# A change to a kernel

A Trainium2 kernel in raw Bass. Each change is traced through the code before it is run; then its result is given, and at the end why.

## The inputs

From the reference program:

~~~python
D_MODEL = 1024
BATCH = 1
SEQ = 256
DEPTH = 2
GRID_W = 64
Q_BLOCK = 128
HEAD_DIM = 64
ROPE_THETA = 10000.0
EPS = 1e-6
NEG_INF = -1e30
A_HEADS = 8
A_KV_HEADS = 2
B_HEADS = 8
B_BRANCHES = ((128, 1), (512, 4), (2048, 16))
NUM_BUCKETS = 32
REL_MAX_DISTANCE = 1024
C_HEADS = 16
C_Q_RANK = 256
C_KV_RANK = 128
C_NOPE_DIM = 64
C_ROPE_DIM = 32
C_V_DIM = 64
D_FF = 4 * D_MODEL
A_Q_W = A_HEADS * HEAD_DIM
A_KV_W = A_KV_HEADS * HEAD_DIM
B_W = B_HEADS * HEAD_DIM
AB_IN_W = A_Q_W + 2 * A_KV_W + 3 * B_W
AB_OUT_IN = A_Q_W + B_W
C_DOWN_W = C_Q_RANK + C_KV_RANK + C_ROPE_DIM
C_QK_DIM = C_NOPE_DIM + C_ROPE_DIM
C_OUT_IN = C_HEADS * C_V_DIM
N_EVEN = (DEPTH + 1) // 2
N_ODD = DEPTH // 2
N_MIXERS = 4
RMS_EPS = 1e-6
D_FF_2 = ((8 * D_MODEL // 3 + 255) // 256) * 256
DA_HEAD_DIM = 64
DA_HEADS = D_MODEL // (2 * DA_HEAD_DIM)
DA_QBLOCK = 128
RT_HEADS = 4
RT_KEY_DIM = D_MODEL // RT_HEADS
RT_VAL_DIM = 2 * RT_KEY_DIM
RT_CHUNK = 128
SG_WIDTH = 3 * D_MODEL
SG_GROUPS = 8
def setup_inputs(seed=0):
    out = dict(first_inputs(seed))
    for name, value in second_inputs(seed + 1).items():
        if name != "x":
            out[name + "_2"] = value
    return out
def setup_inputs(seed=0):
    import zlib
    import numpy as np
    out = dict(_drawn_inputs(seed))
    spreads = {}
    factors = {'norm_mix_g': 4.603,
     'a_q_norm_g': 8.0,
     'a_k_norm_g': 8.0,
     'c_q_norm_g': 8.0,
     'c_kv_norm_g': 4.633,
     'ffn1_norm_2': 3.913,
     'ffn2_norm_2': 5.488,
     'da_q_gain_2': 7.313,
     'da_k_gain_2': 7.709,
     'da_subln_2': 10.739,
     'rt_subln_2': 58.045}
    for name, (base, spread) in spreads.items():
        noise = np.random.default_rng([zlib.crc32(name.encode()), seed]).standard_normal(out[name].shape)
        drawn = base * np.exp(spread * noise) if base else spread * noise
        out[name] = __import__('jax').numpy.asarray(drawn.astype(out[name].dtype))
    for name, factor in factors.items():
        out[name] = (out[name] * factor).astype(out[name].dtype)
    return out
~~~

## The kernel

This version passes the check below. Parts that the changes do not touch are left out, as marked.

~~~python
from contextlib import ExitStack
import math
import numpy as np
import concourse.bass as bass
from concourse import mybir
F32 = mybir.dt.float32
F32R = mybir.dt.float32r
BF16 = mybir.dt.bfloat16
ALU = mybir.AluOpType
ACT = mybir.ActivationFunctionType
AX_X = mybir.AxisListType.X
P = 128
# ... lines 13 to 16 left out
SLAB = 2048
IN_W = SLAB // KC
OUT_K = SLAB // D
RAW = 6
SPLIT = 3
# ... lines 22 to 24 left out
HD = 64
A_HEADS, B_HEADS, C_HEADS, DA_HEADS, RT_HEADS = 8, 8, 16, 8, 4
C_NOPE, C_ROPE, C_RANK = 64, 32, 256
# ... lines 28 to 44 left out
FIRST = {}
# ... lines 46 to 85 left out
C_ALL = C_DEC + RT_HEADS * TB * T
KR_TAB = 4 * T + T + P
G_AQ, G_AK, G_CQ, G_CKV, G_DQ, G_DK, G_SUB, G_RT = 0, 1, 2, 4, 5, 6, 7, 8
G_ALL = G_RT + RT_HEADS * RT_DV // P
def after(static, i, step):
    return static if i is None else i * step + static
def program(nc, weights, x, gains, columns, consts, rel_bias, lam, rope_gain, scratch, out):
    with ExitStack() as ctx:
# ... lines 94 to 97 left out
        raw = sb("raw", [P, RAW, SLAB])
        whi = sb("whi", [P, SPLIT, SLAB], F32R)
        wlo = sb("wlo", [P, SPLIT, SLAB], F32R)
# ... lines 101 to 138 left out
        decay = tabs[:, 0:RT_HEADS * TB * T].rearrange("p (h n) -> p h n", h=RT_HEADS)
# ... lines 140 to 142 left out
        raw_loaded = [sem(f"raw_loaded{k}") for k in range(RAW)]
        hi_ready = sem("hi_ready")
        lo_ready = sem("lo_ready")
# ... lines 146 to 165 left out
        def S(name):
            if name not in SEMS:
                SEMS[name] = sem(name)
            return SEMS[name]
        def W(part, n, k, lo, hi, width=IN_W):
            return part[:, n % SPLIT, k * width + lo:k * width + hi]
        def first_high(act, part):
            half = slice(part * SLAB // 2, (part + 1) * SLAB // 2)
            if part == 0:
                act.wait_ge(S("first_half"), 16)
            else:
                act.wait_ge(raw_loaded[0], 16)
            nc.scalar.copy(whi[:, 0, half], raw[:, 0, half]).then_inc(S("first_half") if part == 0 else hi_ready, 1)
        def first_low(dve, part):
            half = slice(part * SLAB // 2, (part + 1) * SLAB // 2)
            if part == 0:
                dve.wait_ge(S("first_half"), 17)
            else:
                dve.wait_ge(hi_ready, 1)
            nc.vector.tensor_tensor(wlo[:, 0, half], raw[:, 0, half], whi[:, 0, half].bitcast(F32),
                                    ALU.subtract).then_inc(S("first_half") if part == 0 else lo_ready, 1)
        def split_high(act, m, i=None):
            act.wait_ge(raw_loaded[m % RAW], after(16 * (m // RAW + 1), i, 16))
            if m >= SPLIT:
                act.wait_ge(slab_used, after(m - SPLIT + 1, i, RAW))
            nc.scalar.copy(whi[:, m % SPLIT, :], raw[:, m % RAW, :]).then_inc(hi_ready, 1)
        def split_low(dve, m, i=None):
            dve.wait_ge(hi_ready, after(m + 1, i, RAW))
            nc.vector.tensor_tensor(wlo[:, m % SPLIT, :], raw[:, m % RAW, :],
                                    whi[:, m % SPLIT, :].bitcast(F32),
                                    ALU.subtract).then_inc(lo_ready, 1)
        def split_low_half(dve, m, part):
            if part == 0:
                dve.wait_ge(hi_ready, m + 1)
            half = slice(part * SLAB // 2, (part + 1) * SLAB // 2)
# ... lines 201 to 206 stand in the diff
            return nc.tensor.matmul(out_ap, sl, mh, start=False, stop=last)
        def project_features(n, bank, blocks=(0, 1)):
            for j in blocks:
                for k in range(KC):
                    mm = three(bank[:, j * T:(j + 1) * T],
                               W(whi, n, k, j * P, (j + 1) * P), W(wlo, n, k, j * P, (j + 1) * P),
                               xh[:, k, :], xl[:, k, :], k == 0, k == KC - 1)
            return mm
        def high_side(n, bank, j):
            for k in range(KC):
                for side in (xh, xl):
                    nc.tensor.matmul(bank[:, j * T:(j + 1) * T], W(whi, n, k, j * P, (j + 1) * P), side[:, k, :],
                                     start=k == 0 and side is xh, stop=False)
        def low_side(n, bank, j):
            for k in range(KC):
                mm = nc.tensor.matmul(bank[:, j * T:(j + 1) * T], W(wlo, n, k, j * P, (j + 1) * P), xh[:, k, :],
                                      start=False, stop=k == KC - 1)
            return mm
        def project_wide(n, banks, blocks=(0, 1)):
            for j in blocks:
                bank = banks[j]
                for k0 in range(0, KC, 2):
                    for k in (k0, k0 + 1):
                        mm = nc.tensor.matmul(bank, W(whi, n, k, j * P, (j + 1) * P),
                                              xhl[:, k, :, :].rearrange("p a n -> p (a n)"), start=k == 0, stop=False)
                    for k in (k0, k0 + 1):
                        mm = nc.tensor.matmul(bank[:, 0:T], W(wlo, n, k, j * P, (j + 1) * P), xh[:, k, :],
                                              start=False, stop=k == KC - 1)
            return mm
        def project_tokens(n, bank, lo=0, hi=IN_W, blocks=range(TB)):
            w = hi - lo
            for t in blocks:
                for k in range(KC):
                    mm = three(bank[:, t * w:(t + 1) * w],
                               xh[:, k, t * P:(t + 1) * P], xl[:, k, t * P:(t + 1) * P],
                               W(whi, n, k, lo, hi), W(wlo, n, k, lo, hi), k == 0, k == KC - 1)
            return mm
        def project_out(n, fh, fl, first=False, last=False, blocks=range(TB), halves=range(2),
                        rows=range(OUT_K)):
            for t in blocks:
                for k in rows:
                    for half in halves:
                        sl = slice(half * 512, half * 512 + 512)
                        mm = three(accs[:, 2 * t + half, :],
                                   fh(k)[:, t * P:(t + 1) * P], fl(k)[:, t * P:(t + 1) * P],
                                   W(whi, n, k, sl.start, sl.stop, D),
                                   W(wlo, n, k, sl.start, sl.stop, D),
                                   first and k == 0, last and k == OUT_K - 1)
            return mm
        def last_slabs(pe, n, f0, f1, q, ready=None, between=None, begun=False):
            if not begun:
                pe.wait_ge(lo_ready, n + 1)
# ... lines 259 to 262 left out
            pe.wait_ge(lo_ready, n + 2)
# ... lines 264 to 278 left out
        def first_tokens(pe, n, q, bank):
            def part(t, first, low):
                for k in range(first, first + 4):
# ... lines 282 to 285 left out
                    else:
                        nc.tensor.matmul(dst, xh[:, k, t * P:(t + 1) * P], W(whi, n, k, 0, T), start=k == 0,
                                         stop=False)
                        nc.tensor.matmul(dst, xh[:, k, t * P:(t + 1) * P], W(wlo, n, k, 0, T), start=False,
                                         stop=False)
                return mm if low else None
            pe.wait_ge(lo_ready, n + 1)
# ... lines 293 to 309 left out
        def first_block(pe, bank):
            def part(t, first, sides):
                for k in range(first, first + 4):
                    act, weight = (xl if sides == "lh" else xh), (wlo if sides == "hl" else whi)
# ... lines 314 to 331 left out
            pe.wait_ge(lo_ready, 1)
# ... lines 333 to 340 left out
        def second_slab(pe, n, bank):
            for t in range(TB):
# ... lines 343 to 347 left out
                pe.wait_ge(lo_ready, n + 1)
                for k in range(KC):
                    mm = nc.tensor.matmul(dst, xh[:, k, t * P:(t + 1) * P], W(wlo, n, k, 0, T), start=False,
                                          stop=k == KC - 1)
            return mm
        def first_wide(pe, n, q):
            def part(first, low):
                for j in range(2):
                    bank = accs[:, j, 0:T]
                    for k in range(first, first + 4):
# ... lines 358 to 360 left out
                        else:
                            nc.tensor.matmul(bank, W(whi, n, k, j * P, (j + 1) * P), xh[:, k, :],
                                             start=k == 0, stop=False)
                            nc.tensor.matmul(bank, W(wlo, n, k, j * P, (j + 1) * P), xh[:, k, :],
                                             start=False, stop=False)
                return mm if low else None
            pe.wait_ge(lo_ready, n + 1)
# ... lines 368 to 377 left out
            pe.wait_ge(lo_ready, n + 2)
# ... lines 379 to 426 left out
        def first_side(act, parts):
            for b in parts:
                t, c0 = b // 2, 4 * (b % 2)
                act.wait_ge(turned, b + 1)
                for c in range(4):
                    ins = nc.scalar.activation(xh[:, c0 + c, t * P:(t + 1) * P], up[b][:, c * P:(c + 1) * P],
                                               ACT.Copy, scale=first_cols[:, c0 + c:c0 + c + 1])
# ... lines 434 to 451 left out
        def raw_scalar(act, q, s, n):
            if q == 0:
# ... lines 454 to 459 left out
                split_high(act, n + 1)
                for t in range(TB):
                    act.wait_ge(x_loaded[t], 16)
                act.sem_inc(h_ready, len(PIECES))
# ... lines 464 to 470 left out
            split_high(act, n + 1)
# ... lines 472 to 496 left out
        def half_bias(dve, s):
            dve.wait_ge(sum_ready, tick(s, 1))
            nc.vector.tensor_scalar(half_sum[:, :], ssq[:, 1:2], 1.0 / D, EPS, ALU.mult, ALU.add
                                    ).then_inc(half_ready, 1)
        def raw_stats(dve, s):
            half_bias(dve, s)
            dve.wait_ge(sum_ready, tick(s, 2))
            nc.vector.tensor_scalar(mean_eps[:, s % 2, 0:1], ssq[:, 0:1], 1.0 / D, EPS, ALU.mult, ALU.add
                                    ).then_inc(half_ready, 1)
            dve.wait_ge(half_ready, STATS[s] + 2)
            nc.vector.scalar_tensor_tensor(mean_eps[:, s % 2, 1:2], ssq[:, 2:3], 1.0 / D, half_sum[:, :],
                                           ALU.mult, ALU.add).then_inc(half_ready, 1)
        def final_stats(dve):
# ... lines 510 to 515 left out
            nc.vector.scalar_tensor_tensor(half_sum[:, :], final_ssq[:, 1:2], 1.0 / D, final_eps[:, 1:2],
                                           ALU.mult, ALU.add).then_inc(half_ready, 1)
            nc.vector.scalar_tensor_tensor(mean_eps[:, second, 0:1], final_ssq[:, 0:1], 1.0 / D, final_eps[:, 0:1],
                                           ALU.mult, ALU.add).then_inc(half_ready, 1)
            dve.wait_ge(half_ready, STATS[FINAL_Q + 1] + 2)
            nc.vector.scalar_tensor_tensor(mean_eps[:, second, 1:2], final_ssq[:, 2:3], 1.0 / D, half_sum[:, :],
                                           ALU.mult, ALU.add).then_inc(half_ready, 1)
# ... lines 523 to 547 left out
        def norm_vector(dve, q, s, n, u=None, factor=1.0):
            if q == 0:
# ... lines 550 to 555 left out
                dve.sem_inc(xn_ready, len(PIECES))
                split_low(dve, n + 1)
                raw_stats(dve, s)
                return
            split_low(dve, n)
# ... lines 561 to 572 left out
            if q in TOKEN_Q:
                split_low(dve, n + 1)
                take_low(dve, q, (3,))
            else:
                take_low(dve, q, (3,))
                split_low(dve, n + 1)
# ... lines 579 to 583 left out
        def add_piece(dve, u, p, n, factor):
# ... lines 585 to 594 left out
            if u in SCALED:
                dve.wait_ge(S("scale_ready"), SCALES.index(SCALED[u]) + 1)
                factor = scale_out[:, SCALED[u] % 2, t:t + 1]
            nc.vector.scalar_tensor_tensor(
                h[:, t, lo:hi], accs[:, 2 * t + lo // 512:2 * t + hi // 512, :].rearrange("p a n -> p (a n)"),
                factor, h[:, t, lo:hi], ALU.mult, ALU.add).then_inc(h_ready, 1)
# ... lines 601 to 613 left out
        def feed(name, kind):
# ... lines 615 to 623 left out
            return order, ins, RAW // (ins + 1)
        def run_feed(eng, name, kind, step):
            order, ins, per = feed(name, kind)
            turns = (len(order) - 4) // RAW
            for s in order[:2]:
                step(eng, name, kind, s, None, per)
            with eng.Fori(0, turns) as i:
                for s in order[2:2 + RAW]:
                    step(eng, name, kind, s, i, per)
            for s in order[2 + turns * RAW:]:
                step(eng, name, kind, s, None, per)
        def run_feed_tensor(pe, name, kind, q, q_next):
# ... lines 636 to 639 left out
            turns = (len(order) - 4) // RAW
            for s in order[2:2 + RAW]:
                feed_tensor(pe, name, kind, s, None, per)
            with pe.Fori(1, turns) as i:
                for s in order[2:2 + RAW]:
                    feed_tensor(pe, name, kind, s, i, per)
            for s in order[2 + turns * RAW:-2]:
# ... lines 647 to 659 left out
        def feed_tensor(pe, name, kind, s, i, per):
            what, g, j, n = s
            pe.wait_ge(lo_ready, after(n + 1, i, RAW))
# ... lines 663 to 678 left out
        def feed_scalar(act, name, kind, s, i, per):
            what, g, j, n = s
            if ahead(n, name, kind, 1):
                split_high(act, n + 2, i)
# ... lines 683 to 690 left out
            if kind == "mlp":
                act.wait_ge(slab_used, after(n + 1, i, RAW))
                nc.scalar.copy(flat2(slot), first_parts if begin else sum_parts(g == 1)[1]).then_inc(S("feed_side"), 1)
            elif j == 0:
                act.wait_ge(slab_used, after(n + 1, i, RAW))
                nc.scalar.copy(flat2(slot), first_parts if begin else sum_parts(0)[1]).then_inc(S("feed_side"), 1)
            else:
                act.wait_ge(S("feed_sum"), after(SUMS[name] + 3 * g + 2, i, 3 * per))
                nc.scalar.activation(slot, slot, ACT.Silu).then_inc(S("feed_act"), 1)
                act.wait_ge(slab_used, after(n + 1, i, RAW))
# ... lines 701 to 705 left out
        def feed_vector(dve, name, kind, s, i, per):
            what, g, j, n = s
            if ahead(n, name, kind, 2):
                split_low(dve, n + 2, i)
# ... lines 710 to 717 left out
            def whole(part, second):
                if begin:
                    dve.sem_inc(S("feed_sum"), 1)
                else:
                    nc.vector.tensor_tensor(flat2(part), sum_parts(second)[0], flat2(part), ALU.add
# ... lines 723 to 780 left out
        def kind_bank(kind):
            s = KINDS.index(kind)
# ... lines 783 to 798 left out
        def ab_tensor(pe):
            def piece(s, j):
                n = n_ab + s
                if j == 0:
                    if s in (3, 4):
                        pe.wait_ge(hi_ready, n + 1)
                    else:
                        pe.wait_ge(lo_ready, n + 1)
# ... lines 807 to 815 left out
                if s in (3, 4) and j == 0:
                    high_side(n, ab_bank(s), 0)
                    pe.wait_ge(lo_ready, n + 1)
# ... lines 819 to 855 left out
            def turn(u):
# ... lines 857 to 889 left out
            pe.wait_ge(lo_ready, n_ab + 3)
# ... lines 891 to 898 left out
            turn(0)
            for c in range(1, 6):
                scores(c)
                turn(2 * c - 1)
# ... lines 903 to 907 left out
                turn(2 * c)
            scores(6)
            turn(11)
            pe.wait_ge(lo_ready, n_abo + 1)
# ... lines 912 to 917 left out
            turn(12)
            scores(7)
            turn(13)
            pe.wait_ge(lo_ready, n_abo + 2)
# ... lines 922 to 924 left out
            turn(14)
            out_piece(1, blocks=(1,), halves=(0,))
            turn(15)
# ... lines 928 to 932 left out
        def ab_scalar(act):
            def high(s):
                split_high(act, n_ab + s)
# ... lines 936 to 941 left out
            def root(i):
                act.wait_ge(S("ab_sums"), i + 1)
                act.wait_ge(S("scale_ready"), SCALES.index("ab_eps") + 1)
                g = GROUPS[KINDS[i]]
                for t in range(TB):
                    ins = nc.scalar.activation(std8[:, i % 2, g * t:g * t + g], sums8[:, i % 2, g * t:g * t + g],
                                               ACT.Sqrt, bias=eps_ab[:, t:t + 1], scale=1.0 / HD)
# ... lines 949 to 953 left out
            def v_copy(s, dst, lo):
                act.wait_ge(slab_used, n_ab + s + 1)
                act.wait_ge(rstd_ready, ROOTS[0] + 1)
                for t in range(TB):
                    ins = nc.scalar.activation(dst[:, t, :], ab_bank(s)[:, t * T + lo:(t + 1) * T], ACT.Copy,
                                               scale=rstd[:, t:t + 1])
                ins.then_inc(S("ab_v"), 1)
            def exps(u):
# ... lines 962 to 964 left out
                for b in range(TB):
                    dst = prob4[:, u % 4, b * T:(b + 1) * T]
                    src = dst if u >= A_HEADS else head_bank(u)[:, b * T:(b + 1) * T]
                    nc.scalar.activation(dst, src, ACT.Exp, bias=nmx[:, u % 4, b:b + 1], scale=HD ** -0.5,
# ... lines 969 to 1017 left out
        def ab_vector(dve):
            def low(s):
                split_low(dve, n_ab + s)
            def sums(i):
# ... lines 1022 to 1024 left out
                nc.vector.tensor_reduce(sums8[:, i % 2, 0:TB * g],
                                        square_tok[:, 0:TB * g * HD].rearrange("p (g n) -> p g n", n=HD),
                                        AX_X, ALU.add).then_inc(S("ab_sums"), 1)
            def normed(i):
# ... lines 1029 to 1034 left out
                scale = rstd8[:, i % 2, 0:TB * g].rearrange("p (t h) -> p t h", t=TB).unsqueeze(3).broadcast_to(
                    [P, TB, g, HD])
                nc.vector.tensor_tensor(unit, by_head(kind_bank(kind)), scale, ALU.mult).then_inc(S("ab_normed"), 1)
            def roped(i):
# ... lines 1039 to 1055 left out
                nc.vector.tensor_tensor(flat, flat, flat_cross, ALU.add).then_inc(S("ab_roped"), 1)
# ... lines 1057 to 1064 left out
            def front(u):
# ... lines 1066 to 1070 left out
                else:
# ... lines 1072 to 1075 left out
                    for b in range(TB):
                        nc.vector.tensor_tensor_reduce(
                            prob4[:, u % 4, b * T:(b + 1) * T], head_bank(u)[:, b * T:(b + 1) * T],
                            toep[:, i, (1 - b) * P:(1 - b) * P + T], 1.0, -3.0e38, ALU.add, ALU.max,
# ... lines 1080 to 1115 left out
            for c in range(1, 8):
                front(2 * c)
                front(2 * c + 1)
                if c == 1:
                    dve.wait_ge(S("rope_ready"), 7)
                    nc.vector.tensor_tensor(roped_tok, roped_tok, cross_tok, ALU.add).then_inc(S("ab_roped"), 1)
                if c in (1, 2, 4, 5):
                    plain((1, 2, 4, 5).index(c))
# ... lines 1124 to 1134 left out
        def table_vector(dve):
            dve.wait_ge(S("rel_table"), 1)
            nc.vector.scalar_tensor_tensor(tab_sb[:, :], up[3][:, :], 8.0, cnt_sb[:, :],
                                           ALU.mult, ALU.add).then_inc(S("rel_sum"), 1)
# ... lines 1139 to 1153 left out
        def c_tensor(pe):
# ... lines 1155 to 1160 left out
            def queries(w, bank):
                n = n_c + (2 if w < 4 else 4)
                for m in range(2):
                    j = 2 * (w % 4) + m
                    for k in range(2):
                        mm = three(bank[:, m * T:(m + 1) * T], W(whi, n, k, j * P, (j + 1) * P, D),
                                   W(wlo, n, k, j * P, (j + 1) * P, D), cqh[:, k, :], cql[:, k, :], k == 0, k == 1)
                return mm
            def keys(w, bank):
                n = n_c + 3
                for m in range(2):
                    j = 2 * w + m
                    mm = three(bank[:, m * T:(m + 1) * T], whi[:, n % SPLIT, j * P:(j + 1) * P],
                               wlo[:, n % SPLIT, j * P:(j + 1) * P], ckh, ckl, True, True)
                return mm
            def vals(t, hf, bank):
                n = n_c + 3
                sl = slice(1024 + hf * 512, 1536 + hf * 512)
                return three(bank, ckh[:, t * P:(t + 1) * P], ckl[:, t * P:(t + 1) * P],
                             whi[:, n % SPLIT, sl], wlo[:, n % SPLIT, sl], True, True)
# ... lines 1181 to 1193 left out
            def turn(u):
# ... lines 1195 to 1219 left out
            pe.wait_ge(lo_ready, n_c + 2)
# ... lines 1221 to 1224 left out
            pe.wait_ge(lo_ready, n_c + 3)
# ... lines 1226 to 1233 left out
            pe.wait_ge(lo_ready, n_c + 4)
# ... lines 1235 to 1248 left out
            turn(0)
            scores(1)
            turn(1)
            pe.wait_ge(S("c_low_half"), 1)
            pe.wait_ge(lo_ready, n_c + 5)
# ... lines 1254 to 1256 left out
            turn(2)
            scores(2)
            turn(3)
# ... lines 1260 to 1263 left out
            turn(4)
            scores(3)
            turn(5)
# ... lines 1267 to 1272 left out
            turn(6)
            scores(4)
            turn(7)
            pe.wait_ge(S("c_low_half"), 2)
            pe.wait_ge(lo_ready, n_co + 1)
# ... lines 1278 to 1283 left out
            turn(8)
            scores(5)
            turn(9)
# ... lines 1287 to 1290 left out
            turn(10)
            scores(6)
            turn(11)
            pe.wait_ge(lo_ready, n_co + 2)
# ... lines 1295 to 1298 left out
            turn(12)
            scores(7)
            turn(13)
# ... lines 1302 to 1304 left out
            turn(14)
            pe.wait_ge(lo_ready, n_co + 3)
            pe.wait_ge(S("att_o_low"), C_BASE // 2 + 6)
            out_piece(2, 0, 0)
            turn(15)
# ... lines 1310 to 1314 left out
        def c_scalar(act):
            def gained(dst, src, column):
                return nc.scalar.activation(dst, src, ACT.Copy, scale=cols[:, column:column + 1])
            def root(i):
                act.wait_ge(S("c_sq"), i + 1)
                for t in range(TB):
                    ins = nc.scalar.activation(std8[:, i, t:t + 1], c_sums[:, i, t:t + 1], ACT.Sqrt,
                                               bias=eps_ab[:, t:t + 1], scale=1.0 / (C_RANK if i else P))
# ... lines 1323 to 1335 left out
            def exps(u):
# ... lines 1337 to 1339 left out
                for b in range(TB):
                    nc.scalar.activation(prob4[:, u % 4, b * T:(b + 1) * T], head_bank(u)[:, b * T:(b + 1) * T],
                                         ACT.Exp, bias=nmx[:, u % 4, b:b + 1], scale=scale_c[:, b:b + 1],
# ... lines 1343 to 1350 left out
            split_high(act, n_c + 2)
# ... lines 1352 to 1354 left out
            split_high(act, n_c + 3)
# ... lines 1356 to 1364 left out
            act.wait_ge(S("scale_ready"), SCALES.index("c_eps") + 1)
            root(0)
            split_high(act, n_c + 4)
# ... lines 1368 to 1395 left out
            split_high(act, n_co)
# ... lines 1397 to 1402 left out
            split_high(act, n_co + 1)
            for c in range(4, 8):
# ... lines 1405 to 1409 left out
                if c in (4, 6):
                    split_high(act, n_co + c // 2)
            turned_copy(15)
            o_high(7)
            split_high(act, n_co + 4)
# ... lines 1415 to 1423 left out
        def c_vector(dve):
# ... lines 1425 to 1463 left out
            split_low(dve, n_c + 2)
# ... lines 1465 to 1470 left out
            split_low(dve, n_c + 3)
# ... lines 1472 to 1477 left out
            for t in range(TB):
                cos_part, sin_part = (kr_terms[:, t, k * C_ROPE:(k + 1) * C_ROPE].unsqueeze(1).broadcast_to(
                    [P, 4, C_ROPE]) for k in range(2))
                nc.vector.tensor_tensor(ckv_tok[:, t, P:T].rearrange("p (r n) -> p r n", r=4), cos_part, sin_part,
                                        ALU.add)
# ... lines 1483 to 1537 left out
            split_low(dve, n_co + 1)
            for c in range(5, 8):
# ... lines 1540 to 1544 left out
                if c != 6:
                    split_low(dve, n_co + (2 if c == 5 else 3))
# ... lines 1547 to 1586 left out
        def da_tensor(pe):
            def qk_part(p, part, t):
                s = 3 * p + part
                if t == 0:
                    pe.wait_ge(lo_ready, n_d + s + 1)
# ... lines 1592 to 1596 left out
                for k in range(4):
                    mm = three(qk_rows(t), xh[:, 4 * part + k, t * P:(t + 1) * P],
                               xl[:, 4 * part + k, t * P:(t + 1) * P],
                               W(whi, n_d + s, k, 0, 512, 512), W(wlo, n_d + s, k, 0, 512, 512),
# ... lines 1601 to 1605 left out
            def v_part(p, t):
                s = 3 * p + 2
                if t == 0:
                    pe.wait_ge(lo_ready, n_d + s + 1)
# ... lines 1610 to 1704 left out
            pe.wait_ge(lo_ready, n_do + 1)
# ... lines 1706 to 1715 left out
            pe.wait_ge(lo_ready, n_do + 2)
# ... lines 1717 to 1727 left out
        def da_scalar(act):
            def high(s):
                split_high(act, n_d + s)
            def v_copy(p):
# ... lines 1732 to 1735 left out
                for t in range(TB):
                    ins = nc.scalar.activation(vd[:, p % 2, t, :], v_bank[:, t * T:(t + 1) * T], ACT.Copy,
                                               scale=rstd[:, t:t + 1])
# ... lines 1739 to 1747 left out
            def root(p, t):
                act.wait_ge(S("d_sums"), 2 * p + t + 1)
                act.wait_ge(S("scale_ready"), SCALES.index("eps") + 1)
                nc.scalar.activation(std8[:, t, :], ssum8[:, t, :], ACT.Sqrt, bias=eps_raw[:, t:t + 1],
                                     scale=1.0 / HD).then_inc(S("d_std"), 1)
            def take(kind, p):
                act.wait_ge(S("d_qk_turned"), qk(kind, p) + 1)
                g = G_DQ if kind == "q" else G_DK
                nc.scalar.activation(qkd[kind][:, 2 * (p % 2):2 * (p % 2) + 2, :].rearrange("p c n -> p (c n)"),
                                     qk_bank[kind], ACT.Copy, scale=cols[:, g:g + 1]).then_inc(S("d_taken"), 1)
            def exps(u):
                act.wait_ge(S("d_neg_max"), u + 1)
                for m in range(2):
                    for b in range(TB):
                        piece = probd[:, u % 2, m, span(b)]
                        at = 2 * (u % 2) + m
                        nc.scalar.activation(piece, piece, ACT.Exp, bias=nmx[:, at, b:b + 1], scale=HD ** -0.5,
# ... lines 1765 to 1776 left out
            def o_high(r):
                act.wait_ge(S("d_o_turned"), r + 1)
                nc.scalar.activation(o_high_of(r), o_turned_bank(r)[:, :].rearrange("p (c n) -> p c n", c=2),
                                     ACT.Copy, scale=ls[:, 4:5]).then_inc(S("d_o_high"), 1)
# ... lines 1781 to 1832 left out
        def da_vector(dve):
            def low(s):
                split_low(dve, n_d + s)
            def sums(p, t):
                dve.wait_ge(S("d_sq"), 2 * p + t + 1)
                nc.vector.tensor_reduce(ssum8[:, t, :], sq_tok[:, t, :].rearrange("p (g n) -> p g n", n=HD),
                                        AX_X, ALU.add).then_inc(S("d_sums"), 1)
# ... lines 1840 to 1849 left out
            def biased(u):
# ... lines 1851 to 1853 left out
                for m in range(2):
                    dve.wait_ge(S("d_scores"), 2 * u + m + 1)
                    for b in range(TB):
                        nc.vector.tensor_tensor_reduce(
                            probd[:, u % 2, m, span(b)], score_banks[m][:, span(b)], slope_dist[:, u % 2, span(b)],
                            1.0, -3.0e38, ALU.add, ALU.max, mx[:, 2 * (u % 2) + m, b:b + 1]
# ... lines 1860 to 1864 left out
            def combined(u):
# ... lines 1866 to 1874 left out
                for b in range(TB):
                    first = probd[:, u % 2, 0, span(b)]
                    nc.vector.scalar_tensor_tensor(first, probd[:, u % 2, 1, span(b)], rlam[:, u % 2, b:b + 1],
                                                   first, ALU.mult, ALU.add).then_inc(S("d_probs"), 1)
            def o_mean(r):
                dve.wait_ge(S("d_o_sq"), r + 1)
                nc.vector.tensor_reduce(osum[:, :], oq_tok.rearrange("p (g n) -> p g n", n=P), AX_X, ALU.add
# ... lines 1882 to 1884 left out
                nc.vector.scalar_tensor_tensor(omean[:, :], osum[:, :], 1.0 / P,
                                               oeps[:, r % 2, :, :].rearrange("p t h -> p (t h)"),
                                               ALU.mult, ALU.add).then_inc(S("d_o_mean"), 1)
# ... lines 1888 to 1939 left out
            biased(7)
            o_low(2)
            combined(7)
            low(14)
            low(15)
            o_mean(3)
            o_normed(3)
            o_low(3)
        def lambda_scalar(act):
            act.wait_ge(S("lam_sums"), 2)
            nc.scalar.activation(ls[:, 2:4], ls[:, 0:2], ACT.Exp).then_inc(S("lam_exp"), 1)
        def lambda_sums(dve):
            dve.wait_ge(lam_loaded, 16)
            for k in range(2):
                nc.vector.tensor_tensor_reduce(sub_rstd[:, k * HD:(k + 1) * HD], lamb[:, 2 * k * HD:(2 * k + 1) * HD],
                                               lamb[:, (2 * k + 1) * HD:(2 * k + 2) * HD], 1.0, 0.0,
                                               ALU.mult, ALU.add, ls[:, k:k + 1]).then_inc(S("lam_sums"), 1)
            nc.vector.tensor_scalar(ls[:, 4:5], cols[:, G_SUB:G_SUB + 1], 1.0 - LAM_INIT, None,
                                    ALU.mult).then_inc(S("lam_step"), 1)
        def lambda_vector(dve):
            dve.wait_ge(S("lam_exp"), 1)
            nc.vector.tensor_tensor(ls[:, 5:6], ls[:, 3:4], ls[:, 2:3], ALU.subtract).then_inc(S("lam_step"), 1)
            dve.wait_ge(S("lam_step"), 2)
            nc.vector.tensor_scalar(ls[:, 3:4], ls[:, 5:6], -LAM_INIT, None, ALU.add).then_inc(S("lam_step"), 1)
            dve.wait_ge(S("lam_step"), 3)
        n_r = FIRST["rt_in"]
        n_ro = FIRST["rt_out"]
        RT_SLABS = 6
        q_rt, k_rt = big[:, 0:2 * T], big[:, 2 * T:4 * T]
        att_rt = hid
        def side_view(tile):
            return tile.rearrange("p (c n) -> p c n", c=2)
        v_rt, gate_rt = (big[:, at * T:(at + 8) * T].rearrange("p (s t n) -> p s t n", s=2, t=TB) for at in (4, 12))
        on_rt = big[:, 20 * T:36 * T].rearrange("p (u t n) -> p u t n", u=RT_HEADS, t=TB)
        rt_junk = xn[:, 0:4 * T].rearrange("p (t n) -> p t n", t=TB)
# ... lines 1975 to 1980 stand in the diff
        def pair_sides(j):
            both = accs[:, 0:2, :] if j in (0, 1, 3) else accs[:, 2:4, :]
            return both[:, :, 0:T], both[:, :, T:2 * T]
        def rt_high(c):
            return hidh[:, (c % 14) // 2, c % 2, :] if c % 14 < 6 else xh[:, c - 6, :]
        def rt_low(c):
            return hidl[:, (c % 14) // 2, c % 2, :] if c % 14 < 6 else xl[:, c - 6, :]
        def rt_features(s):
            return (lambda k: rt_high(2 * s + k)), (lambda k: rt_low(2 * s + k))
        def pair_bank(p):
            return up[1] if p < 3 or p % 2 else up[0]
        def rt_tensor(pe):
            def bank_free(u, j):
                if j == 0 and u >= 1:
                    pe.wait_ge(S("rt_added"), 2 * u)
                if j == 2 and u >= 1:
                    pe.wait_ge(S("rt_gates"), 2 * u)
                if j == 3:
                    pe.wait_ge(S("rt_v"), u + 1)
                if j == 4:
                    pe.wait_ge(S("rt_added"), 2 * u + 1)
            def tokens_part(n, s, t, bank, rows):
                for k in rows:
                    mm = three(bank, xh[:, 4 * s + k, t * P:(t + 1) * P], xl[:, 4 * s + k, t * P:(t + 1) * P],
                               W(whi, n, k, 0, 512, 512), W(wlo, n, k, 0, 512, 512),
                               s == 0 and k == 0, s == 1 and k == 3)
                return mm
            def half_slab(m, half_):
                n, u, j = n_r + m, m // RT_SLABS, m % RT_SLABS
                if half_ == 0:
                    pe.wait_ge(lo_ready, n + 1)
                    bank_free(u, j)
                if j in (2, 3):
                    mm = project_wide(n, pair_of(j), (half_,))
                else:
# ... lines 2016 to 2018 left out
            def first_half_rows(q):
                n, banks = n_r, pair_of(0)
                pe.wait_ge(lo_ready, n + 1)
# ... lines 2022 to 2062 left out
            for m in range(RT_HEADS * RT_SLABS):
                u, j = m // RT_SLABS, m % RT_SLABS
                if m == 0:
                    first_half_rows(8)
                else:
# ... lines 2068 to 2072 left out
                    if m in (8, 9, 14):
                        turn_pair((8, 9, 14).index(m))
                    half_slab(m, 1)
            for s in range(6):
                n = n_ro + s
                pe.wait_ge(lo_ready, n + 1)
                pe.wait_ge(S("r_low"), s + 1)
                project_out(n, *rt_features(s), first=s == 0, blocks=(0,))
                if s == 0:
                    pe.wait_ge(S("rt_gates"), 2 * RT_HEADS)
# ... lines 2083 to 2085 left out
            pe.wait_ge(S("r_low"), 7)
            last_slabs(pe, n_ro + 6, rt_features(6), rt_features(7), 9,
                       ready=lambda: pe.wait_ge(S("r_low"), RT_PAIRS))
        def rt_scalar(act):
            def stats(u):
                act.wait_ge(S("r_values"), u + 1)
                for t in range(TB):
                    ins = nc.scalar.activation(rt_junk[:, t, :], up[2 + t], ACT.Square, accum_out=rt_sums[:, t:t + 1])
                ins.then_inc(S("r_sq"), 1)
                if u == 0:
                    act.wait_ge(S("scale_ready"), SCALES.index("r_eps") + 1)
                act.wait_ge(S("r_sq"), u + 1)
                if u >= 1:
                    act.wait_ge(S("r_rstd"), u)
                for t in range(TB):
                    ins = nc.scalar.activation(std8[:, 0, t:t + 1], rt_sums[:, t:t + 1], ACT.Sqrt,
                                               bias=eps_raw[:, t:t + 1], scale=1.0 / RT_DV)
                ins.then_inc(S("r_std"), 1)
            def high_pair(p):
                act.wait_ge(S("r_turned"), p + 1)
                if p == RT_PAIRS - 1:
                    act.wait_ge(slab_used, n_ro + 1)
                for c in range(2):
                    ins = nc.scalar.activation(rt_high(2 * p + c), pair_bank(p)[:, c * T:(c + 1) * T], ACT.Copy,
                                               scale=cols[:, G_RT + 2 * p + c:G_RT + 2 * p + c + 1])
                ins.then_inc(S("r_high"), 1)
            def gates(u):
                act.wait_ge(slab_used, n_r + RT_SLABS * (u + 1))
                if u == 0:
                    act.wait_ge(rstd_ready, ROOTS[9] + 1)
                if u >= 2:
                    act.wait_ge(S("r_gated"), u - 1)
                for t in range(TB):
                    nc.scalar.activation(gate_rt[:, u % 2, t, :], pair_of(4)[t], ACT.Silu, scale=rstd[:, t:t + 1]
                                         ).then_inc(S("rt_gates"), 1)
# ... lines 2121 to 2127 stand in the diff
                    stats(u - 1)
                if j in (2, 3):
                    act.wait_ge(slab_used, n_r + m + 1)
                    if u >= 1:
                        act.wait_ge(S("r_scores"), u)
                    nc.scalar.copy(side_view((q_rt, k_rt)[j - 2]), pair_sides(j)[1]).then_inc(S("rt_copied"), 1)
                if j == 4:
                    bring_table(ACT.Silu)
                if m in (8, 9, 14):
                    high_pair((8, 9, 14).index(m))
            gates(RT_HEADS - 1)
            stats(RT_HEADS - 1)
            for s in range(5):
                split_high(act, n_ro + s + 2)
                high_pair(s + 3)
            split_high(act, n_ro + 7)
            split_high(act, n_ro + 8)
        def rt_vector(dve):
            def decayed(u):
                dve.wait_ge(S("r_scores"), u + 1)
                if u >= 2:
                    dve.wait_ge(S("r_values"), u - 1)
                for sl in (slice(0, T), slice(T + P, 2 * T)):
                    ins = nc.vector.tensor_tensor(att_rt[:, u % 2, sl], up[0][:, sl], decay[:, u, sl], ALU.mult)
                ins.then_inc(S("r_decayed"), 1)
            def gated(u):
                dve.wait_ge(S("r_std"), u + 1)
                nc.vector.reciprocal(rstd8[:, 0, 0:TB], std8[:, 0, 0:TB]).then_inc(S("r_rstd"), 1)
                dve.wait_ge(S("r_rstd"), u + 1)
                dve.wait_ge(S("rt_gates"), 2 * u + 2)
                for t in range(TB):
                    ins = nc.vector.scalar_tensor_tensor(on_rt[:, u, t, :], up[2 + t], rstd8[:, 0, t:t + 1],
                                                         gate_rt[:, u % 2, t, :], ALU.mult, ALU.mult)
                ins.then_inc(S("r_gated"), 1)
            def low_pair(p):
                dve.wait_ge(S("r_high"), p + 1)
                for c in range(2):
                    ins = nc.vector.scalar_tensor_tensor(rt_low(2 * p + c), pair_bank(p)[:, c * T:(c + 1) * T],
                                                         cols[:, G_RT + 2 * p + c:G_RT + 2 * p + c + 1],
                                                         rt_high(2 * p + c).bitcast(F32), ALU.mult, ALU.subtract)
                ins.then_inc(S("r_low"), 1)
            raw_root(dve, 9)
            dve.wait_ge(half_ready, STATS[9] + 3)
            nc.vector.tensor_scalar(eps_raw[:, :], mean_eps[:, 1, :], EPS, None, ALU.mult
                                    ).then_inc(S("scale_ready"), 1)
            nc.vector.reciprocal(rt_square[:, :], mean_eps[:, 1, :]).then_inc(S("r_square"), 1)
            dve.wait_ge(S("r_square"), 1)
# ... lines 2175 to 2181 stand in the diff
                    dve.wait_ge(slab_used, n_r + m + 1)
                    if u >= 2:
                        dve.wait_ge(S("r_values"), u - 1)
                    for t in range(TB):
                        ins = nc.vector.tensor_scalar(v_rt[:, u % 2, t, :], pair_of(0)[t], rt_square[:, t:t + 1],
                                                      None, ALU.mult)
                    ins.then_inc(S("rt_v"), 1)
                if j in (2, 3):
                    added = side_view((q_rt, k_rt)[j - 2])
                    dve.wait_ge(S("rt_copied"), 2 * u + j - 1)
                    nc.vector.tensor_tensor(added, pair_sides(j)[0], added, ALU.add).then_inc(S("rt_added"), 1)
                if j == 4:
                    decayed(u)
                if m in (8, 9, 14):
                    low_pair((8, 9, 14).index(m))
            gated(RT_HEADS - 1)
            for s in range(5):
                split_low(dve, n_ro + s + 2)
                low_pair(s + 3)
            split_low(dve, n_ro + 7)
        def features(c):
            return (lambda k: xh[:, c + k, :]), (lambda k: xl[:, c + k, :])
        block = ctx.enter_context(nc.Block())
        @block.sync
        def _(sp):
            sp.dma_start(h[:, 0, :], x[0, 0:P, :]).then_inc(x_loaded[0], 16)
            sp.dma_start(raw[:, 0, 0:SLAB // 2], weights[0][:, 0:SLAB // 2]).then_inc(S("first_half"), 16)
            sp.dma_start(h[:, 1, :], x[0, P:T, :]).then_inc(x_loaded[1], 16)
            sp.dma_start(raw[:, 0, SLAB // 2:SLAB], weights[0][:, SLAB // 2:SLAB]).then_inc(raw_loaded[0], 16)
            for n in range(1, RAW):
                sp.dma_start(raw[:, n, :], weights[n]).then_inc(raw_loaded[n], 16)
            turns = SLABS // RAW - 1
            with sp.Fori(0, turns) as i:
                for j in range(RAW):
                    sp.wait_ge(lo_ready, i * RAW + (j + 1))
                    sp.dma_start(raw[:, j, :], weights[bass.ds(i * RAW + (RAW + j), 1), :, :].rearrange(
                        "a p n -> p (a n)")).then_inc(raw_loaded[j], 16)
            for n in range((turns + 1) * RAW, SLABS):
                sp.wait_ge(lo_ready, n - RAW + 1)
                sp.dma_start(raw[:, n % RAW, :], weights[n]).then_inc(raw_loaded[n % RAW], 16)
            END_PIECES = PIECES[0:2] + ((1, 512, 768), (1, 768, D))
            for p, (t, lo, hi) in enumerate(END_PIECES):
# ... lines 2224 to 2227 left out
        def _(pool):
# ... lines 2229 to 2260 left out
            pool.wait_ge(S("rel_stored"), 16)
            diagonals = bass.AP(scratch.tensor, P - 1, [[B_HEADS * REL - 1, P], [REL, B_HEADS], [1, WIN]])
            pool.dma_start(toep, diagonals).then_inc(S("rel_read"), 16)
            pool.dma_start(tabs[:, 2 * T:C_DEC - C_TAB], consts[:, C_TAB + 2 * T:C_DEC]).then_inc(tabs_loaded, 16)
            for q in range(1, 10):
                pool.wait_ge(xn_ready, 3 * q)
                s = q if q < FINAL_Q else q + 1
                pool.dma_start(gain[:, :], gains[s:s + 1, :].broadcast_to([P, D])).then_inc(gain_loaded, 16)
                if q == 2:
                    c_pool(pool)
                if q == FINAL_Q:
                    pool.wait_ge(S("feed_hidden_low"), FED["mlp1"] + 1)
                    pool.dma_start(final_gain, gains[4:5, :].broadcast_to([P, D])).then_inc(S("final_gain"), 16)
                    pool.wait_ge(S("final_gain"), 16)
                    pool.wait_ge(gain_loaded, 16 * q)
                    nc.gpsimd.tensor_tensor(gain[:, :], gain[:, :], final_gain, ALU.mult
                                            ).then_inc(S("gains_joined"), 1)
                    pool.wait_ge(xn_ready, 3 * q + 2)
                    nc.gpsimd.tensor_tensor(h_gained[:, 0, :], h[:, 0, :], final_gain, ALU.mult
                                            ).then_inc(S("final_first"), 1)
                    pool.wait_ge(S("final_first"), 1)
                    pool.wait_ge(S("final_second"), 2)
                    pool.wait_ge(S("final_rstd"), 1)
                    pool.wait_ge(xn_ready, 3 * q + 3)
                    pool.wait_ge(sum_ready, tick(FINAL_Q, 2))
                    for t, lo, hi in PIECES:
                        nc.gpsimd.tensor_scalar(h[:, t, lo:hi], h_gained[:, t, lo:hi], final_rstd[:, t:t + 1], None,
                                                ALU.mult).then_inc(h_ready, 1)
                if q == 5:
                    pool.wait_ge(tabs_loaded, 16)
                    for u in range(DA_HEADS):
                        if u >= 2:
                            pool.wait_ge(S("d_biased"), 4 * (u - 1))
                        nc.gpsimd.tensor_scalar(slope_dist[:, u % 2, :], dist, 8.0 * 2.0 ** (-8.0 * (u + 1) / DA_HEADS),
                                                None, ALU.mult).then_inc(S("d_slope"), 1)
# ... lines 2296 to 2301 stand in the diff
            act.wait_ge(filled, 2)
            bring_table(ACT.Sqrt)
            act.wait_ge(x_loaded[0], 16)
            act.dma_start(tabs[:, 0:T], consts[:, C_TAB:C_TAB + T]).then_inc(S("rope_loaded"), 16)
            raw_scalar(act, 0, 0, FIRST["ab_in"])
            ab_scalar(act)
            norm_scalar(act, 1, 1, FIRST["mlp0"])
            run_feed(act, "mlp0", "mlp", feed_scalar)
            norm_scalar(act, 2, 2, FIRST["c_in"])
            c_scalar(act)
            norm_scalar(act, 3, 3, FIRST["mlp1"])
            run_feed(act, "mlp1", "mlp", feed_scalar)
            norm_scalar(act, FINAL_Q, FINAL_Q, FIRST["swi0"])
            run_feed(act, "swi0", "swi", feed_scalar)
            norm_scalar(act, 5, 6, FIRST["da_in"])
            da_scalar(act)
            norm_scalar(act, 6, 7, FIRST["swi1"])
            run_feed(act, "swi1", "swi", feed_scalar)
            norm_scalar(act, 7, 8, FIRST["swi2"])
            run_feed(act, "swi2", "swi", feed_scalar)
            norm_scalar(act, 8, 9, FIRST["rt_in"])
            rt_scalar(act)
            norm_scalar(act, 9, 10, FIRST["swi3"])
            run_feed(act, "swi3", "swi", feed_scalar)
        @block.vector
        def _(dve):
            norm_vector(dve, 0, 0, FIRST["ab_in"])
            ab_vector(dve)
            dve.wait_ge(cols_loaded, 16)
            dve.wait_ge(tabs_loaded, 16)
            norm_vector(dve, 1, 1, FIRST["mlp0"], 0)
            run_feed(dve, "mlp0", "mlp", feed_vector)
            norm_vector(dve, 2, 2, FIRST["c_in"], 1)
            c_vector(dve)
            norm_vector(dve, 3, 3, FIRST["mlp1"], 2)
# ... lines 2337 to 2351 left out
            for k, lo in enumerate((512, 768)):
                if k == 0:
                    dve.wait_ge(slab_used, SLABS)
                nc.vector.scalar_tensor_tensor(h[:, 1, lo:lo + 256], accs[:, 3, lo - 512:lo - 256],
                                               scale_out[:, SCALED[9] % 2, 1:2],
                                               h[:, 1, lo:lo + 256], ALU.mult, ALU.add).then_inc(h_ready, 1)
# ... lines 2358 to 2388 left out
def constants():
# ... lines 2390 to 2408 left out
    turn = np.arange(HD)
    signed = np.where(turn < HD // 2, -1.0, 1.0)
    for k, table in enumerate([np.cos(ang)[:, turn % 32], np.sin(ang)[:, turn % 32] * signed]):
        c[:, C_TAB + k * P:C_TAB + (k + 1) * P] = table.reshape(TB, P, HD).transpose(1, 0, 2).reshape(P, TB * HD)
    turn = np.arange(C_ROPE)
    cosc = np.cos(angc)[:, turn % 16]
    sinc = np.sin(angc)[:, turn % 16] * np.where(turn < C_ROPE // 2, -1.0, 1.0)
    ones = np.ones((T, C_NOPE))
    for k, table in enumerate([[ones, cosc, sinc], [cosc, sinc, ones]]):
# ... lines 2418 to 2420 left out
    for b in range(TB):
# ... lines 2422 to 2426 left out
        for hd in range(RT_HEADS):
# ... lines 2428 to 2447 left out
def pack(i):
# ... lines 2449 to 2484 left out
    for hd in range(RT_HEADS):
# ... lines 2486 to 2518 left out
~~~

## The check

Each version is built for the chip and then run in the instruction-level simulator with its race detector on. The run must end, and the outputs must be finite and agree with the reference within bounds. A version can fail by a data race, a semaphore race, a deadlock, NaN or inf, wrong values, a read of memory that it has not written, or a refusal by the build. The simulator fills memory that was never written with NaN and refuses most reads of bytes that still belong to an earlier tile.

## Change 1, to the kernel above

~~~diff
--- before.py
+++ after.py
@@ -201,6 +201,17 @@
             nc.vector.tensor_tensor(wlo[:, m % SPLIT, half], raw[:, m % RAW, half],
                                     whi[:, m % SPLIT, half].bitcast(F32),
                                     ALU.subtract).then_inc(S("c_low_half") if part == 0 else lo_ready, 1)
+        def split_negative(act, m):
+            split_high(act, m)
+            nc.scalar.activation(wlo[:, m % SPLIT, :], raw[:, m % RAW, :], ACT.Copy, scale=-1.0
+                                 ).then_inc(S("negative_ready"), 1)
+        def sum_low(pool, m, turn):
+            pool.wait_ge(S("negative_ready"), turn + 1)
+            pool.dma_start(wlo[:, m % SPLIT, :].bitcast(F32), raw[:, m % RAW, :], accum_op=ALU.add
+                           ).then_inc(S("low_summed"), 16)
+        def take_sum(dve, turn):
+            dve.wait_ge(S("low_summed"), 16 * (turn + 1))
+            dve.sem_inc(lo_ready, 1)
         def three(out_ap, sh, sl, mh, ml, first, last):
             nc.tensor.matmul(out_ap, sh, mh, start=first, stop=False)
             nc.tensor.matmul(out_ap, sh, ml, start=False, stop=False)
@@ -1975,6 +1986,7 @@
         rt_square = sb("rt_square", [P, TB])
         rt_sums = sb("rt_sums", [P, TB])
         RT_PAIRS = 2 * RT_HEADS
+        SUMMED = [m for m in range(RT_HEADS * RT_SLABS) if m % RT_SLABS in (2, 3)]
         def pair_of(j):
             first = 0 if j in (0, 1, 3) else 2
             return accs[:, first, :], accs[:, first + 1, :]
@@ -2121,7 +2133,10 @@
             raw_root_scalar(act, 9)
             for m in range(RT_HEADS * RT_SLABS):
                 u, j = m // RT_SLABS, m % RT_SLABS
-                split_high(act, n_r + m + 2)
+                if m + 2 in SUMMED:
+                    split_negative(act, n_r + m + 2)
+                else:
+                    split_high(act, n_r + m + 2)
                 if j == 0 and u >= 1:
                     gates(u - 1)
                 if j == 1 and u >= 1:
@@ -2175,7 +2190,10 @@
             dve.wait_ge(S("decay_loaded"), 16)
             for m in range(RT_HEADS * RT_SLABS):
                 u, j = m // RT_SLABS, m % RT_SLABS
-                split_low(dve, n_r + m + 2)
+                if m + 2 in SUMMED:
+                    take_sum(dve, SUMMED.index(m + 2))
+                else:
+                    split_low(dve, n_r + m + 2)
                 if j == 1:
                     if u >= 1:
                         gated(u - 1)
@@ -2296,6 +2314,8 @@
                 if q == 6:
                     pool.wait_ge(S("d_slope"), DA_HEADS)
                     pool.dma_start(tabs[:, :], consts[:, C_DEC:C_ALL]).then_inc(S("decay_loaded"), 16)
+            for turn, m in enumerate(SUMMED):
+                sum_low(pool, n_r + m, turn)
         @block.scalar
         def _(act):
             act.dma_start(first_in[:, :], columns[:, G_ALL:G_ALL + KC + P]).then_inc(mats_loaded, 16)
~~~

### Trace

1. The hunks in order.
 - Hunk 1 adds `split_negative` (ACT writes `wlo[:, m % SPLIT, :]`, increments `negative_ready`), `sum_low` (a Pool DMA from `raw` into `wlo` with `accum_op=ALU.add`, `low_summed` by 16) and `take_sum` (DVE waits on `low_summed`, increments `lo_ready`).
 - Hunk 2 adds `SUMMED`, the slab numbers with remainder 2 or 3 modulo 6.
 - Hunk 3 picks `split_negative` in `rt_scalar` for those slabs.
 - Hunk 4 picks `take_sum` in `rt_vector` for them.
 - Hunk 5 appends eight `sum_low` calls at the end of the Pool program.

2. Index coverage. `SUMMED` is 2, 3, 8, 9, 14, 15, 20, 21: eight entries. In the loops m runs 0..23, so m + 2 runs 2..25. Slabs 24 and 25 are not in the list, although 26 % 6 would be 2, and they take the old path. ACT, DVE and Pool all visit the eight in ascending order. `negative_ready` ends at 8, `low_summed` at 128, and `lo_ready` still gets one increment per slab. The counts agree.

3. The arithmetic. `whi` is an F32R copy of `raw`. The new activation computes Copy with scale -1.0 into F32R `wlo`, giving the negated rounded value, which equals -`whi` if rounding is symmetric. Adding `raw` through an F32 view gives `raw - whi`, the same quantity that `split_low` computes. Source and destination are both F32, so no cast occurs, and the Trainium skill's DMA page gives accumulation to the GpSimd queue, where this one is issued. Both sides are SBUF, 128 partitions by 2048 floats. The values are right if the order holds. Whether the builder objects to an F32R operand last written through an F32 view is not settled by the printed lines.

4. Does ACT overwrite `wlo` while the PE still reads it? `split_high` runs first and waits `act.wait_ge(slab_used, after(m - SPLIT + 1, i, RAW))`. For slab n_r+2 that is n_r, so slab n_r-1, which held slot (n_r+2) % 3, is finished. The negative write follows on the same queue. Closed by that wait.

5. Does the sum read or write too early? `pool.wait_ge(S("negative_ready"), turn + 1)` stands before the DMA. The negative write is complete by then, and it had waited for `raw_loaded`. Reload of `raw` waits for `lo_ready`, which for these slabs is meant to follow `low_summed`. The intended chain covers both reads of `raw`, provided the `low_summed` and `lo_ready` counts mean what they claim.

6. Can Pool reach the new loop in time? The last trip, q = 9, waits `xn_ready` at 27. Norms 0 to 8 contribute three each, 27, and norm 8 is the one before `rt_in`. The q = 9 trip then issues a gain load and has no branch of its own. Nothing there waits for slab n_r+2, so there is no cycle. Deadlock is closed on the printed lines.

7. What does one `low_summed` value mean? Run turns 0 and 1.
 - ACT, m = 0: `split_negative(n_r+2)` raises `negative_ready` to 1. Pool issues DMA 0 and moves on, as `sum_low` contains no wait on `low_summed`.
 - ACT, m = 1: no `gates` or `stats` at u = 0. `split_negative(n_r+3)` waits `slab_used` at n_r+1, that is slab n_r only. That does not depend on slab n_r+2's low part. `negative_ready` becomes 2.
 - Pool passes its wait for 2 and issues DMA 1. Nothing has required DMA 0 to be finished.
 Both DMAs then increment the same `low_summed`.

8. Does DVE's wait tell them apart? `dve.wait_ge(S("low_summed"), 16 * (turn + 1))` for turn 0 asks for 16. The Trainium skill's DMA page states that each SDMA engine posts its own +1, that they finish independently, and that with two DMAs in flight on one semaphore the count can be filled by the later one's early completions; it asks for one semaphore per in-flight slot. Engines of DMA 1 may therefore supply part of the 16 while DMA 0 still has bytes to land. Could queue order save it? The same page says that DMAs through one engine are not ordered in completion and that nothing orders the 16 engines. The increments are strongly ordered within one engine, yet a fast engine may post for both DMAs before a slow one posts for the first. The suspicion stands: the wait for 16 can be met by different increments.

9. Is overlap only theoretical? Each DMA moves 1 MiB, roughly 6 µs of data movement by the measured plain copy. The gap between negatives is a copy and an activation of 2048 elements each, about 2 × 1.9 µs. DMA 1 is likely issued while DMA 0 is in flight. The same holds for pairs 8/9, 14/15 and 20/21. Across pairs, slab n_r+8 needs `slab_used` at n_r+6, so slabs n_r+2 and n_r+3 were consumed; that separation is sound when the counts are.

10. The `lo_ready` increment. At u = 1, DVE trip m = 5 ends with `split_low(n_r+7)`; trip m = 6 begins `take_sum` for slab n_r+8, a wait and then `dve.sem_inc(lo_ready, 1)`. The wait for `low_summed` 48 depends on ACT and Pool, with no edge from the completion of `split_low(n_r+7)`. The Trainium skill's PSUM page warns that a sequencer-only increment waits for dispatch of earlier work, not completion. So PE's wait for n_r+8 on `lo_ready` may be met by the increment meant for slab n_r+8. At u = 0 this closes, since `dve.wait_ge(S("r_square"), 1)` follows an op behind `split_low(n_r+1)`. By timing the DMA is slower than the subtract, so this one is a second, weaker ambiguity of the same kind.

11. Consequence. An early `take_sum` would let PE read a `wlo` slab still holding -`raw` in some partitions, and sync could reload `raw` early. Those follow from the ambiguous count, which is met first at turn 0.

12. Weighing. Indexing, arithmetic, slot reuse and progress hold. The fault present whatever the timing is the missing order between successive `low_summed` increments and DVE's wait for 16, with the `sem_inc` on `lo_ready` next. The race detector is expected to report the semaphore before any value goes wrong. The remaining doubt is a build refusal over the F32 view of an F32R operand, or a detector that treats one queue's DMAs as ordered.

Verdict before the run: it fails with a semaphore race (chance of passing: 15 in 100).

### Result

The version failed with a semaphore race.

~~~text
SemaphoreRace: DVE (I-3662) waits for semaphore $152 low_summed >= 16, which can be met by Pool (I-229) (incremented it to 16) and also by Pool (I-231) (incremented it to 32): on hardware the wait may pass after either.
~~~

## Trying a fix

Steps 7 and 8 found it: DVE I-3662 waits for low_summed >= 16, and Pool I-229 and I-231, the first two sums, are unordered. `sum_low` must wait for the previous total before issuing. Step 10's same slip on `lo_ready` needs a wait for the earlier count in `take_sum`.

~~~diff
--- before.py
+++ after.py
@@ -207,8 +207,11 @@
                                  ).then_inc(S("negative_ready"), 1)
         def sum_low(pool, m, turn):
+            if turn:
+                pool.wait_ge(S("low_summed"), 16 * turn)
             pool.wait_ge(S("negative_ready"), turn + 1)
             pool.dma_start(wlo[:, m % SPLIT, :].bitcast(F32), raw[:, m % RAW, :], accum_op=ALU.add
                            ).then_inc(S("low_summed"), 16)
-        def take_sum(dve, turn):
+        def take_sum(dve, m, turn):
+            dve.wait_ge(lo_ready, m)
             dve.wait_ge(S("low_summed"), 16 * (turn + 1))
             dve.sem_inc(lo_ready, 1)
@@ -2192,5 +2195,5 @@
                 u, j = m // RT_SLABS, m % RT_SLABS
                 if m + 2 in SUMMED:
-                    take_sum(dve, SUMMED.index(m + 2))
+                    take_sum(dve, n_r + m + 2, SUMMED.index(m + 2))
                 else:
                     split_low(dve, n_r + m + 2)
~~~

Each sum now starts after all 16 increments of the one before, so its increments are ordered after those that DVE's wait counted. Slabs 0 to m-1 give `lo_ready` exactly m, so the new DVE wait can be met and orders the bare increment. Neither wait closes a cycle, and no semaphore or memory is added. The remaining risk is a fault that the first stop hid, chiefly around the F32 view of `wlo` or the accumulating DMA. Chance of passing: 77 in 100.

The patched version passed the check.

The run confirms that the two added waits together satisfy the check; neither was run alone, so the need for the `lo_ready` wait is not proven, and the patched version was not run on a chip. The patch cures the fault: each sum is issued only after the full count of the one before. It gives up the overlap of two sums on the DMA engines and keeps the rest of the change. A separate semaphore for each sum in flight is another way to tell the two counts apart and would leave that overlap.

## Why change 1 failed

The rule comes from the message and from the page that step 8 cites: engines post their +1 independently, so a later DMA can fill an earlier count. Before the change the DVE subtract in `split_low` carried the `lo_ready` increment itself, so no DMA count stood in that path. A chip could be harmed: `lo_ready` could rise before `wlo` is summed, and PE would read unfinished bytes (not run).

The trace in hindsight. Steps 7 and 8 decided it, and they hold.

Step 10 says "At u = 1, DVE trip m = 5"; 5 // 6 is 0, so that trip has u = 0, and trip m = 6 is the first with u = 1. Its missing edge is real in the code, though no message named it, and the patched version closes it with `dve.wait_ge(lo_ready, m)`. Its remark on timing is a guess.

Step 11 says PE could read "-`raw`"; before the sum `wlo` is an F32R tile holding the rounded negative, -`whi` by step 3.

The build doubt of steps 3 and 12 is settled: the program was built, and the patched version keeps the F32 view and passed.

To carry over. When low parts or other data move to accumulating DMAs counted on one semaphore, check that DMA k+1 cannot be issued before DMA k's full count has been reached. If it can, a cumulative target of 16 * (k + 1) does not identify DMA k.
